# A change to a kernel

A Trainium2 kernel in raw Bass for eight cores. Each change is traced through the code before it is run; then its result is given, and at the end why.

## The inputs

From the reference program:

~~~python
D_MODEL = 1024
BATCH = 1
SEQ = 512
DEPTH = 1
MEM_LEN = 256
EPS = 1e-6
ROPE_THETA = 10000.0
HG_HEADS = 4
HG_DK = 128
HG_DV = 128
HG_WIDTH = HG_HEADS * HG_DK
HG_CHUNK = 64
DSA_HEADS = 8
DSA_Q_LORA = 256
DSA_KV_LORA = 128
DSA_NOPE = 64
DSA_ROPE = 32
DSA_VDIM = 64
DSA_WIDTH = DSA_HEADS * DSA_VDIM
IDX_HEADS = 8
IDX_DIM = 64
TOPK_MAX = 256
Q_BLOCK = 128
MEM_HEADS = 4
MEM_DH = 128
MEM_WIDTH = MEM_HEADS * MEM_DH
D_FF = 4 * D_MODEL
N_BRANCH = 3
IN_SPLITS = (HG_WIDTH, HG_WIDTH, HG_WIDTH, HG_WIDTH,
             DSA_Q_LORA, DSA_KV_LORA, DSA_ROPE, IDX_DIM, IDX_HEADS,
             MEM_WIDTH,
             N_BRANCH * D_MODEL)
IN_WIDTH = sum(IN_SPLITS)
kernel_name = 'hybrid_hgrn2_dsa_memxattn_block'
_drawn_inputs = setup_inputs
def setup_inputs(seed: int = 0) -> dict:
    key = jax.random.key(seed)
    ks = jax.random.split(key, 32)
    f32 = jnp.float32
    def nrm(k, shape, fan_in):
        return jax.random.normal(k, shape, f32) * fan_in ** -0.5
    def gain(k, shape):
        return 1.0 + 0.05 * jax.random.normal(k, shape, f32)
    L = DEPTH
    return {
        'x': jax.random.normal(ks[0], (BATCH, SEQ, D_MODEL), f32),
        'mem': jax.random.normal(ks[1], (BATCH, MEM_LEN, D_MODEL), f32),
        'attn_norm_w': gain(ks[2], (L, D_MODEL)),
        'w_in': nrm(ks[3], (L, D_MODEL, IN_WIDTH), D_MODEL),
        'hgrn_lower_bounds': 0.5 * jax.random.normal(ks[4], (L + 1, HG_WIDTH), f32),
        'hgrn_out_norm_w': gain(ks[5], (L, HG_WIDTH)),
        'dsa_q_norm_w': gain(ks[6], (L, DSA_Q_LORA)),
        'dsa_kv_norm_w': gain(ks[7], (L, DSA_KV_LORA)),
        'dsa_kidx_norm_w': gain(ks[8], (L, IDX_DIM)),
        'dsa_w_uq': nrm(ks[9], (L, DSA_Q_LORA, DSA_HEADS, DSA_NOPE), DSA_Q_LORA),
        'dsa_w_qr': nrm(ks[10], (L, DSA_Q_LORA, DSA_HEADS, DSA_ROPE), DSA_Q_LORA),
        'dsa_w_uk': nrm(ks[11], (L, DSA_HEADS, DSA_NOPE, DSA_KV_LORA), DSA_NOPE),
        'dsa_w_uv': nrm(ks[12], (L, DSA_HEADS, DSA_KV_LORA, DSA_VDIM), DSA_KV_LORA),
        'dsa_w_qidx': nrm(ks[13], (L, DSA_Q_LORA, IDX_HEADS, IDX_DIM), DSA_Q_LORA),
        'mem_norm_w': gain(ks[14], (L, D_MODEL)),
        'w_mem_kv': nrm(ks[15], (L, D_MODEL, 2 * MEM_WIDTH), D_MODEL),
        'w_br_hgrn': nrm(ks[16], (L, HG_WIDTH, D_MODEL), HG_WIDTH),
        'w_br_dsa': nrm(ks[17], (L, DSA_WIDTH, D_MODEL), DSA_WIDTH),
        'w_br_mem': nrm(ks[18], (L, MEM_WIDTH, D_MODEL), MEM_WIDTH),
        'w_out': nrm(ks[19], (L, D_MODEL, D_MODEL), D_MODEL),
        'mlp_norm_w': gain(ks[20], (L, D_MODEL)),
        'w_mlp_up': nrm(ks[21], (L, D_MODEL, D_FF), D_MODEL),
        'w_mlp_down': nrm(ks[22], (L, D_FF, D_MODEL), D_FF),
        'final_norm_w': gain(ks[23], (D_MODEL,)),
    }
def setup_inputs(seed=0):
    import zlib
    import numpy as np
    out = dict(_drawn_inputs(seed))
    spreads = {}
    factors = {'hgrn_out_norm_w': 15.557,
     'dsa_q_norm_w': 3.111,
     'dsa_kv_norm_w': 5.195,
     'dsa_kidx_norm_w': 3.577,
     'mem_norm_w': 8.0,
     'mlp_norm_w': 3.957}
    for name, (base, spread) in spreads.items():
        noise = np.random.default_rng([zlib.crc32(name.encode()), seed]).standard_normal(out[name].shape)
        drawn = base * np.exp(spread * noise) if base else spread * noise
        out[name] = __import__('jax').numpy.asarray(drawn.astype(out[name].dtype))
    for name, factor in factors.items():
        out[name] = (out[name] * factor).astype(out[name].dtype)
    return out
~~~

## The kernel

This version passes the check below. Parts that the changes do not touch are left out, as marked.

~~~python
from contextlib import ExitStack
import numpy as np
from concourse import mybir
CORES = 8
P = 128
D = 1024
T = 512
M = 256
Q = T // CORES
KT, TT, MT = D // P, T // P, M // P
EPS = 1e-6
H = 4
HP = H // 2
LEVELS = [32, 16, 8, 4, 2, 1]
NL = len(LEVELS)
DH = 8
JH = DH // 2
NOPE, ROPE, VD, LAT, QL, IDX = 64, 32, 64, 128, 256, 64
QK = IDX + ROPE
TOPK = 128
ROUNDS = TOPK // 8
SM = QL + DH + LAT + QK
# ... lines 23 to 27 left out
NEG = -1.0e30
TAKEN = -3.0e38
GROUPS = 4
N = 512
V_ATTN, V_MEM, V_MLP, V_LB = 0, KT, 2 * KT, 3 * KT
N_COLS = 3 * KT + 2 * H
R_Q, R_KV, R_KI, R_HG = 0, QL, QL + LAT, QL + LAT + IDX
# ... lines 35 to 44 stand in the diff
             ("PT", 0), ("mO",), ("PT", 1), ("pv", 0), ("PT", 2), ("pv", 1),
# ... lines 46 to 49 left out
UNITS_OF = {"sm": 1, "hf": 1, "proj": 2, "km": 1, "vm": 1, "mq": 2, "hqg": 4, "hv": 1, "gate": 4, "br": 2,
            "out": 4, "up": 4, "down": 4}
WIDTH_OF = {"sm": KT // 2 * SM, "proj": N_PROJ}
SPLIT = ("sm", "hf", "km", "vm", "hv")
SPREAD_OVER_TWO = {"sm": TT, "vm": MT, "hv": TT}
# ... lines 55 to 60 left out
SLOTS = 8
# ... lines 62 to 75 stand in the diff
        return [("qir",), ("qn",)]
# ... lines 77 to 81 left out
    for step in PE_ORDER:
        for key in banks_of(step):
# ... lines 84 to 90 left out
def last_bank(step):
    if step[0] == "pv":
        return ("pv",) if step[1] == JH - 1 else None
    if step[0] == "down":
        return ("down",) if step[1] == GROUPS - 1 else None
    if step[0] in SPREAD_OVER_TWO:
        return (step[0], SPREAD_OVER_TWO[step[0]] - 1) if step[1] == 1 else None
    return banks_of(step)[-1]
def unit_table():
    units, first, counted = [], {}, 0
    for step in PE_ORDER:
        first[step] = len(units)
        count = UNITS_OF.get(step[0], 0)
# ... lines 104 to 110 left out
def split_table(units):
    halves, counted = [], 0
    for n, (step, _, signal) in enumerate(units):
        if step[0] in ("hf", "km"):
            halves += [(n, 0, ("full", banks_of(step)[0])), (n, 1, signal)]
        elif step[0] in SPLIT:
# ... lines 117 to 123 stand in the diff
    UNITS, FIRST = unit_table()
    HALVES = split_table(UNITS)
    top = [-(-nc.sbuf_base // 32) * 32]
    def region(size):
        at = top[0]
        top[0] += -(-size // 32) * 32
        return at
    def place(name, shape, at=None, dt=f32):
        size = int(np.prod(shape[1:])) * 4
        return nc.alloc_sbuf_tensor_at(name, shape, dt, offset=region(size) if at is None else at)
    RING_AT = [region(UNIT * 4) for _ in range(SLOTS)]
    HI_AT = region(UNIT * 4)
# ... lines 136 to 144 left out
    col = place("col", [P, N_COLS])
    stat = place("stat", [P, 192])
    XH_AT, XL_AT = region(16384), region(16384)
    x_hi = place("x_hi", [P, KT, T], XH_AT, r32)
# ... lines 149 to 155 stand in the diff
    prob = place("prob", [P, JH, T], XS_AT)
# ... lines 157 to 163 stand in the diff
    mn_hi = place("mn_hi", [P, KT, M], MH_AT, r32)
    mn_lo = place("mn_lo", [P, KT, M], ML_AT, r32)
    lev = place("lev", [P, NL, H * Q], KV_AT)
    kmT = place("kmT", [P, H, M], KV_AT)
    vm = place("vm", [P, MT, H * P], KV_AT + 4096)
    lat = place("lat", [P, TT, NLAT])
    ckvT = place("ckvT", [P, T])
    kirT = place("kirT", [QK, T])
    cqT = place("cqT", [P, 2, Q])
    qiT = place("qiT", [QK, JH * P])
    qrT = place("qrT", [QK, JH * P])
    qnT = place("qnT", [P, JH * NOPE])
# ... lines 176 to 186 left out
    qr = place("qr", [P, JH, QK], QX_AT + 4096)
# ... lines 188 to 194 stand in the diff
    olatT = place("olatT", [P, JH * P], RELU_AT)
    final_row = place("final_row", [P, N], RELU_AT + 2048)
    WORK_AT, BIAS_AT = region(2048), region(2048)
    work = place("work", [P, T], WORK_AT)
    x_rb = place("x_rb", [P, T], BIAS_AT)
    bias = place("bias", [P, T], BIAS_AT)
    obT = place("obT", [P, JH, Q], BIAS_AT)
    HG_AT = region(13312)
# ... lines 203 to 209 left out
    mP = place("mP", [P, HP, M], HG_AT + 3072)
# ... lines 211 to 213 left out
    S = place("S", [P, H * P], HG_AT + 9216)
# ... lines 215 to 219 left out
    u = place("u", [P, 2, N], HG_AT + 6144)
# ... lines 221 to 227 stand in the diff
    gated = place("gated", [P, N], GATE_AT + 8192)
# ... lines 229 to 243 stand in the diff
        s = min((s for s in range(len(slots)) if now < until[s]), key=lambda s: (free_from[s], until[s]))
        slot_of.append(s)
        before.append(holder[s])
        holder[s], free_from[s] = signal, now + n / len(UNITS) / 2
    uses, turn_of = {}, []
    for s in slot_of:
        uses[s] = uses.get(s, 0) + 1
        turn_of.append(uses[s])
    ident, fold = cst[:, 0:P], cst[:, P:2 * P]
    st = [0]
    def stats(n):
        st[0] += n
        return stat[:, st[0] - n:st[0]]
# ... lines 257 to 263 stand in the diff
    lbx = stats(6 * H)
    c0, c1, c2, c3 = stats(H), stats(H), stats(H), stats(H)
    w_raw, w_idx = stats(DH), stats(JH)
    m_max, m_nb, m_sum, m_inv = stats(HP), stats(HP), stats(HP), stats(HP)
# ... lines 268 to 272 left out
        at = (h % HP) * P + (h // HP) * Q
# ... lines 274 to 277 left out
    with ctx:
        bank = [ctx.enter_context(nc.psum_tensor(f"bank{n}", [P, N], f32)) for n in range(BANKS)]
        def sem(name):
            return ctx.enter_context(nc.semaphore(name))
        bank_full = [sem(f"bank_full{n}") for n in range(BANKS)]
        bank_taken = [sem(f"bank_taken{n}") for n in range(BANKS)]
        slot_in = [sem(f"slot_in{s}") for s in range(len(slots))]
        unit_used, split_done, second_hi, second_split, half_used = (
# ... lines 286 to 299 stand in the diff
        f_ready, log_f_ready, summed, decayed, kd_ready = (
            sem("f_ready"), sem("log_f_ready"), sem("summed"), sem("decayed"), sem("kd_ready"))
        lev_diff, lev_exp, lev_ready, A_ready, qd_ready = (
            sem("lev_diff"), sem("lev_exp"), sem("lev_ready"), sem("A_ready"), sem("qd_ready"))
# ... lines 304 to 310 left out
        def full(e, key):
            n, fills, _, _ = TURN[key]
            e.wait_ge(bank_full[n], fills)
        def taken(e, key):
            n, _, _, after = TURN[key]
            e.wait_ge(bank_taken[n], after)
        def used(e, signal):
# ... lines 318 to 323 stand in the diff
            at, side, _ = HALVES[n]
            width = WIDTH_OF.get(UNITS[at][0][0], UNIT) // 2
            cs = slice(side * width, (side + 1) * width)
            return slots[slot_of[at]][:, cs], w_hi[n % 2][:, 0:width], w_lo[slot_of[at]][:, cs]
        def bank_of(key):
            return bank[TURN[key][0]]
        def take(instruction, key):
            instruction.then_inc(bank_taken[TURN[key][0]], 1)
        block = ctx.enter_context(nc.Block())
        @block.sync
        def _(sp):
            def load(n):
                s = slot_of[n]
                if before[n]:
# ... lines 338 to 355 stand in the diff
                    sp.dma_start(rk[:], rope_k.rearrange("p (t c) -> p t c", t=TT)).then_inc(const_in, 16)
                    sp.dma_start(rq[:], rope_q).then_inc(const_in, 16)
# ... lines 358 to 368 stand in the diff
                load(n)
            sp.wait_ge(res_ready, 1)
            sp.dma_start(out, res[:]).then_inc(stored, 16)
            sp.wait_ge(stored, 16)
        @block.gpsimd
        def _(pool):
            count = [0]
            def link(instruction):
                count[0] += 1
                instruction.then_inc(pool_step, 1)
                pool.wait_ge(pool_step, count[0])
# ... lines 380 to 394 stand in the diff
                    pool.tensor_tensor(lo, whole, hi.bitcast(f32), ALU.subtract).then_inc(split_done, 1)
                halves_split[0] += count
            def gates_of_forgetting(h):
                pool.wait_ge(forget_made, h + 1)
                pool.tensor_scalar(b[:, h, :], k[:, h, :], c1[:, h:h + 1], c0[:, h:h + 1], ALU.mult,
                                   ALU.add).then_inc(f_ready, 1)
                pool.wait_ge(f_ready, h + 1)
                link(pool.tensor_scalar(ko[:, own(h)], k[:, h, 0:Q], c3[:, h:h + 1], c2[:, h:h + 1], ALU.mult, ALU.add))
# ... lines 403 to 419 stand in the diff
            gates_of_forgetting(3)
# ... lines 421 to 427 left out
        def _(pe):
            def free(key):
                n, _, before_, _ = TURN[key]
                if before_:
                    pe.wait_ge(bank_taken[n], before_)
            def filled(instruction, key):
                instruction.then_inc(bank_full[TURN[key][0]], 1)
# ... lines 435 to 438 left out
            def tell(instruction, signal):
# ... lines 440 to 442 left out
                else:
                    instruction.then_inc(unit_used if kind == "used" else half_used, 1)
            def done_with(instruction, step, n):
                tell(instruction, UNITS[FIRST[step] + n][2])
# ... lines 447 to 456 stand in the diff
                pe.matmul(out_ap, l_hi, r_lo, start=False, stop=False)
# ... lines 458 to 493 left out
            def transposes(key, sources):
                free(key)
                for n, src in enumerate(sources):
                    rows_, width = src.shape[0], src.shape[1]
                    last = pe.transpose(bank_of(key)[0:width, n * rows_:(n + 1) * rows_], src, ident[0:rows_, 0:rows_])
                filled(last, key)
# ... lines 500 to 510 left out
            def sparse_out():
# ... lines 512 to 514 left out
                for h in range(DH):
                    c = (h % JH) * P + (h // JH) * Q
# ... lines 517 to 543 stand in the diff
                                c = SM_FROM if name == "sm" and t else 0
# ... lines 545 to 547 left out
                                if kx == KT - 1 and t < len(keys) - 1:
# ... lines 549 to 564 stand in the diff
                        free(key)
                        h_part, l_part, signal = split_weights(step, n)
# ... lines 567 to 754 left out
        def _(act):
            count = [0]
            def link(instruction):
                count[0] += 1
                instruction.then_inc(act_step, 1)
                act.wait_ge(act_step, count[0])
            def copy(dst, key, src=None, scale=1.0):
                full(act, key)
                take(act.activation(dst, bank_of(key)[:] if src is None else src, ACT.Copy, scale=scale), key)
            def root(dst, ms, done):
# ... lines 765 to 785 stand in the diff
                full(act, ("sm", t))
# ... lines 787 to 793 left out
            for t in range(TT):
                taken(act, ("sm", t))
                link(act.activation(junk_act[:, 0:LAT], lat[:, t, 0:LAT], ACT.Square, scale=LAT ** -0.5,
                                    accum_out=s_ms[:, 1 + t:2 + t]))
                link(act.activation(junk_act[:, 0:IDX], lat[:, t, LAT:LAT + IDX], ACT.Square, scale=IDX ** -0.5,
# ... lines 799 to 807 stand in the diff
                taken(act, ("hf", h))
                act.activation(k[:, h, :], k[:, h, :], ACT.Tanh, scale=0.5).then_inc(forget_made, 1)
# ... lines 810 to 819 left out
            gate_tanh(2)
# ... lines 821 to 826 stand in the diff
                full(act, ("sc", j))
# ... lines 828 to 843 left out
            copy(qT[:], ("qT",), bank_of(("qT",))[:, 0:H * Q])
# ... lines 845 to 852 stand in the diff
            gate_tanh(1)
# ... lines 854 to 866 left out
            copy(mqT[:], ("mqT",), bank_of(("mqT",))[:, 0:HP * P])
# ... lines 868 to 877 stand in the diff
                act.activation(prob[:, j, :], prob[:, j, :], ACT.Exp, bias=d_max[:, j:j + 1],
                               accum_out=d_sum[:, j:j + 1]).then_inc(d_exped, 1)
# ... lines 880 to 913 left out
        def _(dve):
            count = [0]
            def link(instruction):
                count[0] += 1
                instruction.then_inc(dve_step, 1)
                dve.wait_ge(dve_step, count[0])
            def refine(rs, ms):
                sq = newton[:, 0:rs.shape[-1]]
                link(dve.reciprocal(rs, rs))
                link(dve.tensor_tensor(sq, rs, rs, ALU.mult))
# ... lines 924 to 962 stand in the diff
            dve.wait_ge(s_root, 1)
            link(refine(s_rs, s_ms))
            dve.wait_ge(const_in, 80)
# ... lines 966 to 983 left out
            link(rotate(kir[:, :, 0:IDX], lat[:, :, LAT:LAT + IDX], rk[:, :, 0:IDX], rk[:, :, IDX:2 * IDX],
# ... lines 985 to 994 stand in the diff
# ... lines 995 to 1002 left out
                take(dve.tensor_tensor(k[:, h, :], bank_of(("hf", h))[:], x_rb[:], ALU.mult), ("hf", h))
# ... lines 1004 to 1050 left out
            for n, m in enumerate(LEVELS):
                pairs = bo[:].rearrange("p (n m) -> p n m", m=2 * m)
# ... lines 1053 to 1068 stand in the diff
            dve.wait_ge(lev_exp, 1)
# ... lines 1070 to 1088 left out
            def merge(br, first=False):
# ... lines 1090 to 1093 left out
                taken(dve, ("br", br))
# ... lines 1095 to 1105 stand in the diff
                     ("lg", j))
                taken(dve, ("lg", j))
                dve.tensor_reduce(d_max[:, j:j + 1], prob[:, j, :], axis=AX.X, op=ALU.max, negate=True).then_inc(d_maxed, 1)
# ... lines 1109 to 1119 left out
                last = dve.tensor_scalar(oc[:, j * P:(j + 1) * P], bank_of(("mO",))[:, j * P:(j + 1) * P], m_inv[:, j:j + 1],
                                         None, ALU.mult)
# ... lines 1122 to 1126 left out
            for n, side in enumerate(SIDES):
# ... lines 1128 to 1132 left out
                dve.tensor_tensor(merged[:, cs], merged[:, cs], gated[:, cs], ALU.add).then_inc(merged_ready, 1)
# ... lines 1134 to 1139 stand in the diff
                full(dve, key)
# ... lines 1141 to 1159 left out
    const = np.concatenate([s == t, s % Q == t % Q], axis=1).astype(np.float32)
    s, t = s[:Q], t[:, :Q]
    levmask = np.concatenate([(s // (2 * m) == t // (2 * m)) & (s % (2 * m) < m) & (t % (2 * m) >= m) for m in LEVELS]
                             + [s == t], axis=1).astype(np.float32)
    own = core * Q + np.arange(Q)
    place = np.concatenate([own, own[0] - (T - Q) + np.arange(T - Q)])
    seen = (place[None, :] >= 0) & (place[None, :] <= own[:, None])
    mask = np.where(np.concatenate([seen, seen]), 0.0, NEG).astype(np.float32)
# ... lines 1168 to 1174 left out
        return np.concatenate(out, axis=1).astype(np.float32)
    rope_k = table(np.maximum(place, 0)).reshape(TT, P, 2 * QK).transpose(1, 0, 2).reshape(P, TT * 2 * QK)
# ... lines 1177 to 1179 left out
    hq, hf, hv, hg, sm = (n * H * P for n in range(5))
# ... lines 1181 to 1195 left out
    proj = np.concatenate([np.concatenate([per_head[:, JH * s:JH * (s + 1)].reshape(QL, -1),
                                           a["dsa_w_uq"][0][:, JH * s:JH * (s + 1)].reshape(QL, -1)], axis=1)
                           for s in range(2)], axis=1)
    hqg = np.concatenate([w_in[:, c + s * hh:c + (s + 1) * hh] for s in range(2) for c in (hq, hg)], axis=1)
    br = {0: "w_br_hgrn", 1: "w_br_dsa", 2: "w_br_mem"}
    up, down = a["w_mlp_up"][0], a["w_mlp_down"][0]
    made = {}
    for step in PE_ORDER:
# ... lines 1204 to 1231 left out
    stream = np.zeros((len(units), P, UNIT), np.float32)
# ... lines 1233 to 1235 left out
def lay_out(inputs):
    a = {n: np.asarray(v) for n, v in inputs.items()}
    ukz = np.zeros((P, DH, LAT), np.float32)
    for h in range(DH):
        ukz[NOPE * (h % 2):NOPE * (h % 2 + 1), h] = a["dsa_w_uk"][0][h]
    cols = np.concatenate([a["attn_norm_w"].reshape(KT, P), a["mem_norm_w"].reshape(KT, P),
                           a["mlp_norm_w"].reshape(2, KT // 2, P).transpose(1, 0, 2).reshape(KT, P),
                           a["hgrn_lower_bounds"].reshape(2 * H, P)]).T
    def both(row):
# ... lines 1245 to 1251 stand in the diff
    maps = []
    for core in range(CORES):
        const, levmask, mask, rope_k, rope_q = shape_constants(core)
        own = tokens[core * Q:(core + 1) * Q]
# ... lines 1256 to 1265 stand in the diff
    from concourse.bass_utils import run_bass_kernel_spmd
    nc = bacc.Bacc("TRN2", target_bir_lowering=False, num_devices=CORES)
    maps = [{f"in_{n}": np.ascontiguousarray(m[n]) for n in ARGS} for m in lay_out(inputs)]
# ... lines 1269 to 1275 left out
~~~

## The check

Each version is built for the chip and then run in the instruction-level simulator with its race detector on. The run must end, and the outputs must be finite and agree with the reference within bounds. A version can fail by a data race, a semaphore race, a deadlock, NaN or inf, wrong values, a read of memory that it has not written, or a refusal by the build. The simulator fills memory that was never written with NaN and refuses most reads of bytes that still belong to an earlier tile.

## Change 1, to the kernel above

~~~diff
--- before.py
+++ after.py
@@ -35,10 +35,10 @@
 N_ROWS = R_HG + HP * P
 N_PROJ = 2 * JH * (QK + NOPE)
 UNIT = 2048
-PE_ORDER = ([("xT",), ("sm", 0), ("sm", 1), ("rs",), ("hf", 0), ("cqT",), ("ckvT",), ("proj",), ("kirT",),
-             ("gate", 2), ("hf", 1), ("qiT",), ("qrT",), ("qnT",)] +
+PE_ORDER = ([("sm", 0), ("sm", 1), ("rs",), ("hf", 0), ("cqT",), ("ckvT",), ("proj",), ("kirT",), ("mms",),
+             ("gate", 2), ("hf", 1), ("mrs",), ("qiT",), ("qrT",), ("qnT",)] +
             [("sc", j) for j in range(JH)] + [("hqg",), ("hv", 0), ("gate", 0), ("hv", 1), ("qT",)] +
-            [("kdT", t) for t in range(TT)] + [("memT", n) for n in range(4)] + [("gate", 1), ("S",)] +
+            [("kdT", t) for t in range(TT)] + [("gate", 1), ("S",)] +
             [("lev", h) for h in range(H)] +
             [("km", 0), ("o",), ("mq",), ("km", 1), ("oaT",), ("mqT",), ("qa", 0), ("qa", 1),
              ("vm", 0), ("br", 0), ("vm", 1), ("mL",), ("lg", 0), ("lg", 1), ("mP",), ("lg", 2), ("lg", 3),
@@ -62,14 +62,14 @@
 BANKS = 8
 def banks_of(step):
     name, at = step[0], step[1:]
+    if step == ("sm", 1):
+        return [("ms",)]
     if name in SPREAD_OVER_TWO:
         return [(name, t) for t in range(SPREAD_OVER_TWO[name])] if at[0] == 0 else []
     if step in WITHIN:
         return WITHIN[step]
     if step in BY_HALVES:
         return [step + (side,) for side in SIDES]
-    if name == "xT":
-        return [(name, kk) for kk in range(KT)]
     if name in ("hf", "km"):
         return [(name, 2 * at[0]), (name, 2 * at[0] + 1)]
     if name == "proj":
@@ -117,7 +117,7 @@
             counted += 1
             halves += [(n, 0, ("half", counted)), (n, 1, signal)]
     return halves
-def hybrid_block(nc, x, mem, stream, ukz, wuv, const, rope_k, rope_q, levmask, mask, cols, rows, final_rows, out):
+def hybrid_block(nc, x, xown, mem, stream, ukz, wuv, const, rope_k, rope_q, levmask, mask, cols, rows, final_rows, out):
     f32, r32 = mybir.dt.float32, mybir.dt.float32r
     ALU, ACT, AX = mybir.AluOpType, mybir.ActivationFunctionType, mybir.AxisListType
     TURN = bank_turns()
@@ -149,7 +149,8 @@
     x_lo = place("x_lo", [P, KT, T], XL_AT, r32)
     xq = place("xq", [P, KT, Q])
     XS_AT = region(16384)
-    xs = place("xs", [P, TT, D], XS_AT)
+    xr = place("xr", [P, KT, T], XS_AT)
+    msq = place("msq", [P, KT, M], XS_AT)
     b = place("b", [P, H, T], XS_AT)
     k = place("k", [P, H, T], XS_AT + 8192)
     kdT = place("kdT", [P, TT, H * P], XS_AT + 8192)
@@ -157,7 +158,11 @@
     uT = place("uT", [P, GROUPS, N], XS_AT)
     probT = place("probT", [P, JH, T], XS_AT + 8192)
     MEM_AT = region(8192)
-    memn = place("memn", [P, MT, D], MEM_AT)
+    sq = place("sq", [P, 4, T], MEM_AT)
+    memr = place("memr", [P, KT, M], MEM_AT)
+    MSUM_AT = region(M * 4)
+    msum = place("msum", [P, M], MSUM_AT)
+    m_rb = place("m_rb", [P, M], MSUM_AT)
     V_AT = region(8192)
     v = place("v", [P, TT, H * P], V_AT)
     MH_AT, ML_AT, KV_AT, FREE_AT = XH_AT, XH_AT + 8192, XL_AT, XL_AT + 8192
@@ -188,7 +193,9 @@
     qn = place("qn", [P, JH * NOPE], QX_AT + 5632)
     uk = place("uk", [P, DH * LAT], QX_AT)
     uv = place("uv", [P, DH * VD], QX_AT + 4096)
-    xo = place("xo", [P, N])
+    XO_AT = region(N * 4)
+    xo = place("xo", [P, N], XO_AT)
+    xsum = place("xsum", [P, T], XO_AT)
     RELU_AT = region(4096)
     relu = place("relu", [P, 2, T], RELU_AT)
     Am = place("Am", [Q, 2, (NL + 1) * Q], RELU_AT)
@@ -221,7 +228,6 @@
     res = place("res", [P, N], HG_AT + 10240)
     GATE_AT = region(6 * N * 4)
     junk_act = place("junk_act", [P, D], GATE_AT)
-    junk_dve = place("junk_dve", [P, D], GATE_AT + 4096)
     gate = {br: place(f"gate{br}", [P, N], GATE_AT + n * N * 4) for n, br in enumerate((2, 0, 1))}
     levk = place("levk", [P, NL, H * Q], GATE_AT + 6144)
     merged = place("merged", [P, N], GATE_AT + 6144)
@@ -229,15 +235,18 @@
     mgT = place("mgT", [P, N], GATE_AT + 10240)
     if top[0] > nc.sbuf_top:
         raise ValueError(f"{top[0] - nc.sbuf_top} bytes too many")
-    extra = [(("hv", TT - 1), FREE_AT), (("vm", MT - 1), MH_AT), (("vm", MT - 1), ML_AT), (("vm", MT - 1), HI_AT),
-             (("mO",), KV_AT), (("memT", 3), MEM_AT), (("o",), V_AT), (("pv",), XS_AT + 8192)]
-    early = [(None, V_AT, ("hv", 0)), (None, HG_AT, ("sc", 0)), (("qn",), GATE_AT + N * 4, ("gate", 0))]
-    places = ([(None, at, None) for at in RING_AT] + [(key, at, None) for key, at in extra] + early)
-    slots = [place(f"slot{n}", [P, UNIT], at) for n, (_, at, _) in enumerate(places)]
-    w_lo = [place(f"w_lo{n}", [P, UNIT], at, r32) for n, (_, at, _) in enumerate(places)]
-    holder = [("full", key) if key else None for key, _, _ in places]
-    free_from = [max(i for i, step in enumerate(PE_ORDER) if last_bank(step) == key) if key else 0 for key, _, _ in places]
-    until = [PE_ORDER.index(step) if step else len(PE_ORDER) for _, _, step in places]
+    extra = [(("full", ("hv", TT - 1)), FREE_AT, ("hv", 1)), (("full", ("vm", MT - 1)), MH_AT, ("vm", 1)),
+             (("full", ("vm", MT - 1)), ML_AT, ("vm", 1)), (("full", ("vm", MT - 1)), HI_AT, ("vm", 1)),
+             (("full", ("mO",)), KV_AT, ("mO",)), (("mem", KT), MEM_AT, ("gate", 1)), (("full", ("o",)), V_AT, ("o",)),
+             (("full", ("pv",)), XS_AT + 8192, ("pv", JH - 1))]
+    early = [(None, V_AT, None, ("hv", 0)), (None, HG_AT, None, ("sc", 0)),
+             (("full", ("qn",)), GATE_AT + N * 4, ("proj",), ("gate", 0))]
+    places = [(None, at, None, None) for at in RING_AT] + [spot + (None,) for spot in extra] + early
+    slots = [place(f"slot{n}", [P, UNIT], spot[1]) for n, spot in enumerate(places)]
+    w_lo = [place(f"w_lo{n}", [P, UNIT], spot[1], r32) for n, spot in enumerate(places)]
+    holder = [spot[0] for spot in places]
+    free_from = [PE_ORDER.index(spot[2]) if spot[2] else 0 for spot in places]
+    until = [PE_ORDER.index(spot[3]) if spot[3] else len(PE_ORDER) for spot in places]
     slot_of, before = [], []
     for n, (step, _, signal) in enumerate(UNITS):
         now = PE_ORDER.index(step)
@@ -257,7 +266,7 @@
     eps, eps_4, one, tick = stats(1), stats(1), stats(1), stats(1)
     x_ms, x_rs, x_rq, x_rh = stats(TT), stats(TT), stats(1), stats(1)
     b_last = stats(H)
-    m_ms, m_rs = stats(MT), stats(MT)
+    m_ms, m_rs, m_half = stats(MT), stats(MT), stats(MT)
     s_ms, s_rs = stats(9), stats(9)
     o_ms, o_rs = stats(HP), stats(HP)
     newton = stats(12)
@@ -286,14 +295,15 @@
             sem("unit_used"), sem("split_done"), sem("second_hi"), sem("second_split"), sem("half_used"))
         x_hi_made, xq_made, mn_hi_made, own_scales_made, forget_made = (
             sem("x_hi_made"), sem("xq_made"), sem("mn_hi_made"), sem("own_scales_made"), sem("forget_made"))
-        x_in = [[sem(f"x_in{side}_{t}") for t in range(TT)] for side in range(2)]
-        mem_in, ident_in, first_half_in, first_in, const_in, uk_in, uv_in, final_in = (
-            sem("mem_in"), sem("ident_in"), sem("first_half_in"), sem("first_in"),
-            sem("const_in"), sem("uk_in"), sem("uv_in"), sem("final_in"))
+        x_in = [sem(f"x_in{c}") for c in range(KT // 2)]
+        first_half_in = [sem("first_half_in0"), sem("first_half_in1")]
+        mem_in, ident_in, first_in, const_in, uk_in, uv_in, xo_in, final_in = (
+            sem("mem_in"), sem("ident_in"), sem("first_in"),
+            sem("const_in"), sem("uk_in"), sem("uv_in"), sem("xo_in"), sem("final_in"))
         dve_step, act_step, pool_step = sem("dve_step"), sem("act_step"), sem("pool_step")
-        eps_set, x_even_squared, x_odd_squared, x_root, x_rstd = (
-            sem("eps_set"), sem("x_even_squared"), sem("x_odd_squared"), sem("x_root"), sem("x_rstd"))
-        m_squared, m_root, m_rstd, m_scaled = sem("m_squared"), sem("m_root"), sem("m_rstd"), sem("m_scaled")
+        eps_set, x_lo_made, x_squared, x_summed, x_root, x_rstd = (
+            sem("eps_set"), sem("x_lo_made"), sem("x_squared"), sem("x_summed"), sem("x_root"), sem("x_rstd"))
+        m_squared, m_summed, m_rstd, mn_lo_made = sem("m_squared"), sem("m_summed"), sem("m_rstd"), sem("mn_lo_made")
         sqrt_loaded, lb_diff, lb_exp, lb_ready = sem("sqrt_loaded"), sem("lb_diff"), sem("lb_exp"), sem("lb_ready")
         s_root, lat_normed, keys_roped, cq_normed = sem("s_root"), sem("lat_normed"), sem("keys_roped"), sem("cq_normed")
         q_roped, relu_used = sem("q_roped"), sem("relu_used")
@@ -318,6 +328,8 @@
             kind, what = signal
             if kind == "full":
                 full(e, what)
+            elif kind == "mem":
+                e.wait_ge(mn_lo_made, what)
             else:
                 e.wait_ge(unit_used if kind == "used" else half_used, what)
         def half_parts(n):
@@ -338,18 +350,16 @@
                     used(sp, before[n])
                 step, _, _ = UNITS[n]
                 width = WIDTH_OF.get(step[0], UNIT)
-                at = width // 2 if n == 0 else 0
-                sp.dma_start(slots[s][:, at:width], stream[n][:, at:width]).then_inc(slot_in[s], 16)
+                sp.dma_start(slots[s][:, 0:width], stream[n][:, 0:width]).then_inc(slot_in[s], 16)
+            sp.dma_start(col[:], cols).then_inc(first_in, 16)
+            for c in range(KT // 2):
+                sp.dma_start(xr[:, 2 * c:2 * c + 2, :], x[c].rearrange("p (k t) -> p k t", k=2)).then_inc(x_in[c], 16)
+                n, width = c // 2, WIDTH_OF["sm"] // 2
+                cs = slice(c % 2 * width, (c % 2 + 1) * width)
+                sp.dma_start(slots[slot_of[n]][:, cs], stream[n][:, cs]).then_inc(
+                    slot_in[slot_of[n]] if c % 2 else first_half_in[n], 16)
             sp.dma_start(cst[:], const).then_inc(ident_in, 16)
-            sp.dma_start(col[:], cols).then_inc(first_in, 16)
-            for side in range(2):
-                cs = slice(side * N, (side + 1) * N)
-                for t in range(TT):
-                    sp.dma_start(xs[:, t, cs], x[t * P:(t + 1) * P, cs]).then_inc(x_in[side][t], 16)
-                if side == 0:
-                    sp.dma_start(slots[slot_of[0]][:, 0:WIDTH_OF["sm"] // 2],
-                                 stream[0][:, 0:WIDTH_OF["sm"] // 2]).then_inc(first_half_in, 16)
-            for n in range(len(UNITS)):
+            for n in range(2, len(UNITS)):
                 step, at, _ = UNITS[n]
                 if at == 0 and step == ("hf", 0):
                     sp.dma_start(row[:], rows).then_inc(const_in, 16)
@@ -358,11 +368,14 @@
                     sp.dma_start(causal[:], mask).then_inc(const_in, 16)
                     sp.dma_start(lmask[:], levmask).then_inc(const_in, 16)
                 if at == 0 and step == ("proj",):
-                    sp.dma_start(memn[:], mem.rearrange("(n p) d -> p n d", p=P)).then_inc(mem_in, 16)
+                    sp.wait_ge(x_summed, KT - 1)
+                    sp.dma_start(memr[:], mem.rearrange("p (k m) -> p k m", k=KT)).then_inc(mem_in, 16)
                 if at == 0 and step == ("km", 0):
                     full(sp, ("qnT",))
                     sp.dma_start(uk[:], ukz).then_inc(uk_in, 16)
                     sp.dma_start(uv[:], wuv).then_inc(uv_in, 16)
+                    full(sp, ("ms",))
+                    sp.dma_start(xo[:], xown).then_inc(xo_in, 16)
                 if at == 0 and step == ("up", 2):
                     full(sp, ("o",))
                     sp.dma_start(final_row[:], final_rows).then_inc(final_in, 16)
@@ -380,15 +393,12 @@
             halves_split = [0]
             def split(count):
                 for n in range(halves_split[0], halves_split[0] + count):
-                    if n == 1:
+                    if n in (0, 2):
                         continue
                     at = HALVES[n][0]
                     slot = slot_of[at]
                     whole, hi, lo = half_parts(n)
-                    if n == 0:
-                        pool.wait_ge(first_half_in, 16)
-                    else:
-                        pool.wait_ge(slot_in[slot], 16 * turn_of[at])
+                    pool.wait_ge(slot_in[slot], 16 * turn_of[at])
                     if n >= 2:
                         used(pool, HALVES[n - 2][2])
                     link(pool.tensor_scalar(hi, whole, 1.0, 1.0, ALU.mult, ALU.mult))
@@ -403,17 +413,19 @@
                 link(pool.tensor_scalar(k[:, h, Q:T], k[:, h, Q:T], c3[:, h:h + 1], c2[:, h:h + 1], ALU.mult, ALU.add))
             link(pool.memset(qi[:, :, IDX:QK], 0.0))
             link(pool.memset(qr[:, :, 0:IDX], 0.0))
+            link(pool.memset(m_half, -0.5))
             split(2)
             split(4)
-            for kk in range(KT):
-                taken(pool, ("xT", kk))
+            pool.wait_ge(x_lo_made, KT)
             pool.tensor_tensor(xq[:], x_hi[:, :, 0:Q].bitcast(f32), x_lo[:, :, 0:Q].bitcast(f32), ALU.add).then_inc(xq_made, 1)
-            pool.wait_ge(m_rstd, 1)
-            for mt in range(MT):
-                pool.tensor_scalar(memn[:, mt, :], memn[:, mt, :], m_rs[:, mt:mt + 1], 1.0, ALU.mult,
-                                   ALU.mult).then_inc(m_scaled, 1)
+            pool.wait_ge(m_squared, 1)
+            link(pool.tensor_tensor(msq[:, 0:4, :], msq[:, 0:4, :], msq[:, 4:8, :], ALU.add))
+            link(pool.tensor_tensor(msq[:, 0:2, :], msq[:, 0:2, :], msq[:, 2:4, :], ALU.add))
+            pool.tensor_tensor(msum[:], msq[:, 0, :], msq[:, 1, :], ALU.add).then_inc(m_summed, 1)
+            split(2)
+            taken(pool, ("mms",))
+            pool.tensor_tensor(m_rs, m_ms, m_half, ALU.pow).then_inc(m_rstd, 1)
             pool.wait_ge(lb_ready, 1)
-            split(2)
             gates_of_forgetting(0)
             gates_of_forgetting(1)
             gates_of_forgetting(2)
@@ -447,10 +459,10 @@
             def split_weights(step, side):
                 at = FIRST[step]
                 n = [half_[:2] for half_ in HALVES].index((at, side))
-                if n == 1:
-                    pe.wait_ge(second_split, 1)
+                if n in (0, 2):
+                    pe.wait_ge(second_split, n // 2 + 1)
                 else:
-                    pe.wait_ge(split_done, n if n else 1)
+                    pe.wait_ge(split_done, max(n - 1, 1))
                 return half_parts(n)[1:] + (HALVES[n][2],)
             def three(out_ap, l_hi, l_lo, r_hi, r_lo, first, last):
                 pe.matmul(out_ap, l_hi, r_hi, start=first, stop=False)
@@ -517,27 +529,26 @@
                     last = pe.matmul(bank_of(("ob",))[VD * (h % 2):VD * (h % 2 + 1), (h // 2) * Q:(h // 2 + 1) * Q],
                                      uv[:, h * VD:(h + 1) * VD], olatT[:, c:c + Q], start=True, stop=True)
                 filled(last, ("ob",))
+            def sums_of_squares(key, summed_, count, squares, n):
+                pe.wait_ge(summed_, count)
+                free(key)
+                for t in range(n):
+                    last = pe.matmul(bank_of(key)[:, t:t + 1], squares[:, t * P:(t + 1) * P], one, start=True, stop=True)
+                filled(last, key)
             for step in PE_ORDER:
                 name, at = step[0], step[1:]
-                if name == "xT":
-                    pe.wait_ge(ident_in, 16)
-                    for side, t, i in ((side, t, i) for side in range(2) for t in range(TT) for i in range(KT // 2)):
-                        kk = side * KT // 2 + i
-                        if i == 0:
-                            pe.wait_ge(x_in[side][t], 16)
-                        last = pe.transpose(bank_of(("xT", kk))[:, t * P:(t + 1) * P], xs[:, t, kk * P:(kk + 1) * P], ident)
-                        if t == TT - 1:
-                            filled(last, ("xT", kk))
-                elif name in SPREAD_OVER_TWO:
+                if name in SPREAD_OVER_TWO:
                     keys = [(name, t) for t in range(SPREAD_OVER_TWO[name])]
                     hi, lo = (mn_hi, mn_lo) if name == "vm" else (x_hi, x_lo)
                     width, per = (SM if name == "sm" else N), KT // 4
                     for side in range(2):
+                        if step == ("sm", 1) and side == 1:
+                            sums_of_squares(("ms",), x_summed, KT - 1, xsum, TT)
                         h_part, l_part, signal = split_weights(step, side)
                         for kk in range(per):
                             kx = (at[0] * 2 + side) * per + kk
                             if name == "sm":
-                                taken(pe, ("xT", kx))
+                                pe.wait_ge(x_lo_made, kx + 1)
                             for t, key in enumerate(keys):
                                 if kx == 0:
                                     free(key)
@@ -549,16 +560,17 @@
                                     filled(last, key)
                         tell(last, signal)
                 elif name == "rs":
+                    pe.wait_ge(ident_in, 16)
                     pe.wait_ge(x_rstd, 1)
                     transposes(step, [x_rs[:, t:t + 1].to_broadcast([P, P]) for t in range(TT)])
-                elif name == "memT":
-                    pe.wait_ge(m_scaled, MT)
-                    transposes(step, [memn[:, mt, kk * P:(kk + 1) * P] for kk in (2 * at[0], 2 * at[0] + 1)
-                                      for mt in range(MT)])
+                elif name == "mms":
+                    sums_of_squares(step, m_summed, 1, msum, MT)
+                elif name == "mrs":
+                    pe.wait_ge(m_rstd, 1)
+                    transposes(step, [m_rs[:, mt:mt + 1].to_broadcast([P, P]) for mt in range(MT)])
                 elif name in ("hf", "km"):
                     if name == "km" and at[0] == 0:
-                        for n in range(4):
-                            taken(pe, ("memT", n))
+                        pe.wait_ge(mn_lo_made, KT)
                     hi, lo, width = (x_hi, x_lo, T) if name == "hf" else (mn_hi, mn_lo, M)
                     for n in range(2):
                         key = (name, 2 * at[0] + n)
@@ -765,21 +777,23 @@
                 act.activation(dst, ms, ACT.Sqrt, bias=eps).then_inc(done, 1)
             act.wait_ge(eps_set, 1)
             act.activation(tick, eps, ACT.Sqrt).then_inc(sqrt_loaded, 1)
-            def square(dst, src, done):
-                act.activation(junk_act[:], src, ACT.Square, scale=D ** -0.5, accum_out=dst).then_inc(done, 1)
             act.wait_ge(first_in, 16)
-            for kk in range(KT):
-                if kk == KT // 2:
-                    act.wait_ge(slot_in[slot_of[0]], 16)
-                    whole, hi, _ = half_parts(1)
+            for c in range(KT // 2):
+                act.wait_ge(x_in[c], 16)
+                for kk in (2 * c, 2 * c + 1):
+                    act.activation(x_hi[:, kk, :], xr[:, kk, :], ACT.Copy,
+                                   scale=col[:, V_ATTN + kk:V_ATTN + kk + 1]).then_inc(x_hi_made, 1)
+                if c % 2 == 0:
+                    act.wait_ge(first_half_in[c // 2], 16)
+                    if c:
+                        used(act, HALVES[0][2])
+                    whole, hi, _ = half_parts(c)
                     act.activation(hi, whole, ACT.Copy).then_inc(second_hi, 1)
-                full(act, ("xT", kk))
-                act.activation(x_hi[:, kk, :], bank_of(("xT", kk))[:], ACT.Copy,
-                               scale=col[:, V_ATTN + kk:V_ATTN + kk + 1]).then_inc(x_hi_made, 1)
-            for n, t in enumerate((0, 2)):
-                square(x_ms[:, t:t + 1], xs[:, t, :], x_even_squared)
-                act.wait_ge(x_even_squared, n + 1)
-            act.wait_ge(x_odd_squared, 2)
+                for kk in (2 * c, 2 * c + 1):
+                    if kk >= 4:
+                        act.wait_ge(x_summed, max(kk - 4, 1))
+                    act.activation(sq[:, kk % 4, :], xr[:, kk, :], ACT.Square).then_inc(x_squared, 1)
+            taken(act, ("ms",))
             root(x_rs, x_ms, x_root)
             act.wait_ge(x_rstd, 1)
             for t in range(TT):
@@ -799,9 +813,8 @@
                                     accum_out=s_ms[:, 1 + TT + t:2 + TT + t]))
             root(s_rs, s_ms, s_root)
             act.wait_ge(mem_in, 16)
-            square(m_ms[:, 0:1], memn[:, 0, :], m_squared)
-            act.wait_ge(m_squared, 2)
-            root(m_rs, m_ms, m_root)
+            act.wait_ge(x_lo_made, KT)
+            act.activation(msq[:], memr[:], ACT.Square).then_inc(m_squared, 1)
             act.wait_ge(lb_diff, 1)
             act.activation(lbx[:, 3 * H:5 * H], lbx[:, H:3 * H], ACT.Exp).then_inc(lb_exp, 1)
             def forget_tanh(h):
@@ -821,6 +834,7 @@
             copy(qiT[:], ("qiT",), bank_of(("qiT",))[0:QK, :])
             copy(qrT[:], ("qrT",), bank_of(("qrT",))[0:QK, :])
             copy(qnT[:], ("qnT",), bank_of(("qnT",))[:, 0:2 * P])
+            copy(m_rb[:], ("mrs",), bank_of(("mrs",))[:, 0:M])
             forget_tanh(2)
             forget_tanh(3)
             for j in range(JH):
@@ -845,8 +859,7 @@
             for t in range(TT):
                 copy(kdT[:, t, :], ("kdT", t))
             for kk in range(KT):
-                full(act, ("memT", kk // 2))
-                act.activation(mn_hi[:, kk, :], bank_of(("memT", kk // 2))[:, kk % 2 * M:(kk % 2 + 1) * M], ACT.Copy,
+                act.activation(mn_hi[:, kk, :], memr[:, kk, :], ACT.Copy,
                                scale=col[:, V_MEM + kk:V_MEM + kk + 1]).then_inc(mn_hi_made, 1)
             act.wait_ge(lev_diff, 1)
             act.activation(lev[:], lev[:], ACT.Exp).then_inc(lev_exp, 1)
@@ -868,10 +881,10 @@
             copy(qaT[:, :, 0:Q], ("qa", 0), bank_of(("qa", 0))[:].rearrange("p (j t) -> p j t", j=JH)[:, :, 0:Q])
             copy(qaT[:, :, Q:P], ("qa", 1), bank_of(("qa", 1))[:].rearrange("p (j t) -> p j t", j=JH)[:, :, Q:P])
             for mt in range(MT):
-                copy(vm[:, mt, :], ("vm", mt))
+                copy(vm[:, mt, :], ("vm", mt), scale=m_rs[:, mt:mt + 1])
             act.wait_ge(m_maxed, 1)
             for j in range(HP):
-                act.activation(mP[:, j, :], bank_of(("mL",))[:, j * M:(j + 1) * M], ACT.Exp, bias=m_nb[:, j:j + 1],
+                act.activation(mP[:, j, :], mP[:, j, :], ACT.Exp, bias=m_nb[:, j:j + 1],
                                scale=MEM_SCALE, accum_out=m_sum[:, j:j + 1]).then_inc(m_exped, 1)
             for j in range(JH):
                 act.wait_ge(d_maxed, j + 1)
@@ -924,39 +937,39 @@
                 link(dve.scalar_tensor_tensor(sq, ms, EPS, sq, ALU.add, ALU.mult))
                 link(dve.tensor_scalar(sq, sq, -0.5, 1.5, ALU.mult, ALU.add))
                 return dve.tensor_tensor(rs, rs, sq, ALU.mult)
-            def square(dst, src, junk, done):
-                dve.tensor_tensor_reduce(out=junk, in0=src, in1=src, scale=1.0 / D, scalar=0.0, op0=ALU.mult,
-                                         op1=ALU.add, accum_out=dst).then_inc(done, 1)
             link(dve.memset(one, 1.0))
             link(dve.memset(s_ms, 1.0))
             link(dve.memset(eps_4, 4.0 * EPS))
             dve.memset(eps, EPS).then_inc(eps_set, 1)
-            for kk in range(KT):
-                if kk == KT // 2:
-                    dve.wait_ge(second_hi, 1)
-                    whole, hi, lo = half_parts(1)
+            dve.wait_ge(first_in, 16)
+            for c in range(KT // 2):
+                for kk in (2 * c, 2 * c + 1):
+                    dve.wait_ge(x_hi_made, kk + 1)
+                    dve.scalar_tensor_tensor(x_lo[:, kk, :], xr[:, kk, :], col[:, V_ATTN + kk:V_ATTN + kk + 1],
+                                             x_hi[:, kk, :].bitcast(f32), ALU.mult, ALU.subtract).then_inc(x_lo_made, 1)
+                if c % 2 == 0:
+                    dve.wait_ge(second_hi, c // 2 + 1)
+                    whole, hi, lo = half_parts(c)
                     dve.tensor_tensor(lo, whole, hi.bitcast(f32), ALU.subtract).then_inc(second_split, 1)
-                dve.wait_ge(x_hi_made, kk + 1)
-                take(dve.scalar_tensor_tensor(x_lo[:, kk, :], bank_of(("xT", kk))[:], col[:, V_ATTN + kk:V_ATTN + kk + 1],
-                                              x_hi[:, kk, :].bitcast(f32), ALU.mult, ALU.subtract), ("xT", kk))
-            for n, t in enumerate((1, 3)):
-                square(x_ms[:, t:t + 1], xs[:, t, :], junk_dve[:], x_odd_squared)
-                dve.wait_ge(x_odd_squared, n + 1)
+                for kk in (2 * c, 2 * c + 1):
+                    dve.wait_ge(x_squared, kk + 1)
+                    if kk > 1:
+                        dve.wait_ge(x_summed, kk - 1)
+                    if kk:
+                        dve.tensor_tensor(xsum[:], sq[:, 0, :] if kk == 1 else xsum[:], sq[:, kk % 4, :],
+                                          ALU.add).then_inc(x_summed, 1)
+            full(dve, ("ms",))
+            take(dve.tensor_scalar(x_ms, bank_of(("ms",))[:, 0:TT], 1.0 / D, None, ALU.mult), ("ms",))
             dve.wait_ge(x_root, 1)
             refine(x_rs, x_ms).then_inc(x_rstd, 1)
             dve.wait_ge(x_rstd, 1)
             link(dve.tensor_copy(x_rq[0:Q, :], x_rs[0:Q, 0:1]))
             link(dve.tensor_copy(x_rq[Q:P, :], x_rs[0:Q, 0:1]))
             dve.tensor_scalar(x_rh, x_rq, 0.5, None, ALU.mult).then_inc(own_scales_made, 1)
-            for side in range(2):
-                link(dve.tensor_copy(xo[side * Q:(side + 1) * Q, :], xs[0:Q, 0, side * N:(side + 1) * N]))
-            dve.wait_ge(first_in, 16)
             a0, a1 = col[:, V_LB:V_LB + H], col[:, V_LB + H:V_LB + 2 * H]
             link(dve.tensor_tensor(lbx[:, 0:H], a0, a1, ALU.max))
             link(dve.tensor_tensor(lbx[:, H:2 * H], a0, lbx[:, 0:H], ALU.subtract))
             dve.tensor_tensor(lbx[:, 2 * H:3 * H], a1, lbx[:, 0:H], ALU.subtract).then_inc(lb_diff, 1)
-            dve.wait_ge(mem_in, 16)
-            square(m_ms[:, 1:2], memn[:, 1, :], junk_dve[:], m_squared)
             taken(dve, ("sm", 0))
             link(dve.tensor_scalar(w_idx[0:Q, :], w_raw[0:Q, 0:JH], DH ** -0.5, None, ALU.mult))
             link(dve.tensor_scalar(w_idx[Q:P, :], w_raw[0:Q, JH:DH], DH ** -0.5, None, ALU.mult))
@@ -985,10 +998,10 @@
                         parts(tmp1, TT, IDX), parts(tmp2, TT, IDX)))
             rotate(kir[:, :, IDX:QK], lat[:, :, LAT + IDX:NLAT], rk[:, :, 2 * IDX:2 * IDX + ROPE],
                    rk[:, :, 2 * IDX + ROPE:2 * QK], parts(tmp1, TT, ROPE), parts(tmp2, TT, ROPE)).then_inc(keys_roped, 1)
-            dve.wait_ge(m_root, 1)
-            refine(m_rs, m_ms).then_inc(m_rstd, 1)
             full(dve, ("kirT",))
             take(dve.tensor_copy(kirT[:], bank_of(("kirT",))[0:QK, :]), ("kirT",))
+            full(dve, ("mms",))
+            take(dve.tensor_scalar(m_ms, bank_of(("mms",))[:, 0:MT], 1.0 / D, EPS, ALU.mult, ALU.add), ("mms",))
             dve.wait_ge(lb_exp, 1)
             e0, e1, total = lbx[:, 3 * H:4 * H], lbx[:, 4 * H:5 * H], lbx[:, 5 * H:6 * H]
             link(dve.tensor_tensor(total, e0, e1, ALU.add))
@@ -1053,16 +1066,10 @@
                 ref = pairs[:, :, m - 1:m].to_broadcast([P, H * Q // (2 * m), 2 * m])
                 link(dve.tensor_tensor(lev[:, n, :].rearrange("p (n m) -> p n m", m=2 * m), pairs, ref, ALU.subtract))
             dve.scalar_tensor_tensor(lev[:], lev[:], -1.0, lev[:], ALU.mult, ALU.min).then_inc(lev_diff, 1)
-            for n in range(4):
-                dve.wait_ge(mn_hi_made, 2 * n + 2)
-                for i in range(2):
-                    kk = 2 * n + i
-                    last = dve.scalar_tensor_tensor(mn_lo[:, kk, :], bank_of(("memT", n))[:, i * M:(i + 1) * M],
-                                                    col[:, V_MEM + kk:V_MEM + kk + 1], mn_hi[:, kk, :].bitcast(f32),
-                                                    ALU.mult, ALU.subtract)
-                    if i == 0:
-                        link(last)
-                take(last, ("memT", n))
+            for kk in range(KT):
+                dve.wait_ge(mn_hi_made, kk + 1)
+                dve.scalar_tensor_tensor(mn_lo[:, kk, :], memr[:, kk, :], col[:, V_MEM + kk:V_MEM + kk + 1],
+                                         mn_hi[:, kk, :].bitcast(f32), ALU.mult, ALU.subtract).then_inc(mn_lo_made, 1)
             taken(dve, ("qT",))
             dve.wait_ge(decayed, 1)
             dve.tensor_tensor(qd[:], qT[:], eb[:], ALU.mult).then_inc(qd_ready, 1)
@@ -1095,11 +1102,13 @@
                 return None if first else dve.tensor_tensor(merged[:], merged[:], gated[:], ALU.add)
             merge(0, True)
             full(dve, ("mL",))
-            link(dve.tensor_reduce(m_max, bank_of(("mL",))[:].rearrange("p (j m) -> p j m", j=HP), axis=AX.X, op=ALU.max))
+            take(dve.tensor_tensor(mP[:], bank_of(("mL",))[:].rearrange("p (j m) -> p j m", j=HP),
+                                   m_rb[:].unsqueeze(1).to_broadcast([P, HP, M]), ALU.mult), ("mL",))
+            taken(dve, ("mL",))
+            link(dve.tensor_reduce(m_max, mP[:], axis=AX.X, op=ALU.max))
             dve.tensor_scalar(m_nb, m_max, -MEM_SCALE, None, ALU.mult).then_inc(m_maxed, 1)
             dve.wait_ge(m_exped, HP)
             link(dve.reciprocal(m_inv, m_sum))
-            take(dve.memset(newton[:, 0:1], 0.0), ("mL",))
             def sparse_max(j):
                 full(dve, ("lg", j))
                 take(dve.scalar_tensor_tensor(prob[:, j, :], bank_of(("lg", j))[:], DSA_SCALE, bias[:], ALU.mult, ALU.add),
@@ -1134,6 +1143,7 @@
             for n, side in enumerate(SIDES):
                 key, cs = ("out", side), slice(n * N // 2, (n + 1) * N // 2)
                 full(dve, key)
+                dve.wait_ge(xo_in, 16)
                 take(dve.tensor_tensor(h1[:, cs], xo[:, cs], bank_of(key)[:, 0:N // 2], ALU.add), key)
                 key = ("hT", side)
                 weight = col[:, V_MLP + n * HP * 2:V_MLP + (n + 1) * HP * 2].unsqueeze(2).to_broadcast([P, 2 * HP, Q])
@@ -1245,7 +1255,7 @@
         return np.repeat(row.reshape(2, -1), Q, axis=0)
     rows = np.concatenate([np.repeat(np.concatenate([a["dsa_q_norm_w"], a["dsa_kv_norm_w"], a["dsa_kidx_norm_w"]], axis=1),
                                      P, axis=0), both(a["hgrn_out_norm_w"])], axis=1)
-    shared = {"mem": a["mem"][0], "stream": weight_units(a), "ukz": ukz.reshape(P, DH * LAT),
+    shared = {"mem": a["mem"][0].T.reshape(KT, P, M).transpose(1, 0, 2).reshape(P, KT * M), "stream": weight_units(a), "ukz": ukz.reshape(P, DH * LAT),
               "wuv": a["dsa_w_uv"][0].transpose(1, 0, 2).reshape(LAT, DH * VD), "cols": cols, "rows": rows,
               "final_rows": both(a["final_norm_w"])}
     tokens = a["x"][0]
@@ -1256,10 +1266,12 @@
         x = np.zeros((T, D), np.float32)
         x[0:Q] = own
         x[T - core * Q:T] = tokens[0:core * Q]
-        maps.append(shared | {"x": x, "const": const,
+        turned = x.T.reshape(KT // 2, 2, P, T).transpose(0, 2, 1, 3).reshape(KT // 2, P, 2 * T)
+        packed = np.concatenate([own[:, 0:N], own[:, N:D]], axis=0)
+        maps.append(shared | {"x": turned, "xown": packed, "const": const,
                               "rope_k": rope_k, "rope_q": rope_q, "levmask": levmask, "mask": mask})
     return maps
-ARGS = ["x", "mem", "stream", "ukz", "wuv", "const", "rope_k", "rope_q", "levmask", "mask", "cols", "rows",
+ARGS = ["x", "xown", "mem", "stream", "ukz", "wuv", "const", "rope_k", "rope_q", "levmask", "mask", "cols", "rows",
         "final_rows"]
 def kernel(**inputs):
     import concourse.bacc as bacc
~~~

### Trace

1. The diff, hunk by hunk.
- `PE_ORDER`/`banks_of`: `xT` and `memT` go; `mms`, `mrs` and bank key `ms` (returned for `("sm", 1)`) come in.
- Signature: `xown` is added.
- Placement: `xr` and `msq` at XS_AT, `sq` and `memr` at MEM_AT, `msum` and `m_rb` in a new 1024-byte region, `xsum` over `xo`; `junk_dve` goes.
- Slot table: explicit (signal, address, free-from, until), with `("mem", KT)` for MEM_AT.
- Stats: `m_half`. Semaphores: `x_lo_made`, `x_squared`, `x_summed`, `m_summed`, `mn_lo_made`, `xo_in`, two `first_half_in`, four `x_in`.
- SP: x arrives transposed, interleaved with the halves of units 0 and 1; mem and xo loads change.
- Pool: halves 0 and 2 are skipped; memory-square sums and `pow` are added.
- PE: `sums_of_squares`, waits on `x_lo_made`, `mms`, `mrs`.
- ACT: x_hi from SBUF, squares, `m_rb` copy, scaled `vm`, in-place exp on `mP`.
- DVE: x_lo, running sum, `m_ms`, mn_lo, `mP` product, `xo_in`.
- Host: transposed x and mem, packed own rows.

2. Host layout. `x.T.reshape(4, 2, P, T).transpose(0, 2, 1, 3)` gives [c, p, k, t], feature c·256+k·128+p. The DMA puts it in `xr[:, 2c+k, :]`, which matches `V_ATTN + kk`. Mem becomes [p, k, m], matching `memr`. `packed` is [128, 512], with own columns 0..511 on partitions 0..63 and the rest on 64..127: the removed `tensor_copy` pair gave the same. ARGS and the signature list the new name in the same position.

3. Weight halves 0..3. Unit 0 is halves 0 and 1, unit 1 is halves 2 and 3. SP: c=0 increments `first_half_in[0]`, c=1 `slot_in` of unit 0, c=2 `first_half_in[1]`, c=3 `slot_in` of unit 1. Later loads begin at n=2. Does the count fit? Pool makes halves 1, 3, 4, 5, giving `split_done` 1, 2, 3, 4. PE waits `max(n - 1, 1)`: n=1 gives 1, n=3 gives 2, n=4 gives 3. Half 0 waits `second_split` 1 and half 2 waits 2. All match.

4. `w_hi[0]` is shared by halves 0, 2 and 4. ACT at c=2 runs `used(act, HALVES[0][2])`, that is ("half", 1), told by PE after half 0. Could this deadlock? PE half 0 needs `second_split` 1 and `x_lo_made` 2, both made by DVE in c=0 from ACT's c=0 work. Nothing later is needed. Half 4 on Pool waits HALVES[2]. The reuse is ordered.

5. Square ring. ACT writes `sq[:, kk % 4]`; for kk=4 it waits `x_summed` 1, kk=5 also 1, kk=6 2, kk=7 3. Sum number s reads `sq[s % 4]`, and sum 1 reads entries 0 and 1 together. So entries 0 and 1 are free at 1, entry 2 at 2, entry 3 at 3. DVE waits `x_squared` kk+1, and `x_summed` kk−1 before updating `xsum` in place: kk=2 waits 1, kk=7 waits 6. DVE's c=1 work reaches 3 before ACT's kk=6, 7 need it. The final value is 7, equal to KT−1 on PE and SP.

6. The `ms` matmuls. Operands are `xsum[:, t*P:(t+1)*P]` [128,128] and `one` [128,1], both fp32; the output is one PSUM column. `one` is set by a linked DVE memset long before `x_summed`. Each column uses `start=True, stop=True`. The Trainium skill on PSUM says `first_mm` clears bits, not data, over the bank, so earlier columns keep their data and nothing accumulates onto them. The open `sm` groups sit under other keys, assigned before `ms` and not yet taken; the body of `bank_turns` is left out. `last_bank(("sm", 1))` still returns ("sm", 3), because it tests SPREAD_OVER_TWO first. DVE takes `ms` after `full`, scaling by 1/D; ACT waits for the take before the root.

7. Does the wait inside `sm` 1 lock? `x_summed` 7 needs ACT and DVE through c=3, which need only `half_used` 1 from PE. It does not.

8. MEM_AT. `memr` is loaded after `x_summed` 7, so every `sq` entry is written and read; 8·256·4 = 8192 bytes fills the region. The SP wait sits at proj, after hf 0 loads, and needs no later weight.

9. XS_AT. ACT writes `msq` (8192 bytes) over xr's first half. DVE's reads are covered by `x_lo_made` 8; ACT's own by `taken(act, ("ms",))`, which follows `x_squared` 8. `b` overwrites `msq` only on Pool after `taken(pool, ("mms",))`, which follows PE after `m_summed`. `k` lies over xr's second half: DVE has finished x_lo, and all squares were waited on. Pool's two folds are linked; the third reads rows 0 and 1.

10. Memory scale. PE `mms` gives two columns from `msum`; DVE writes `m_ms` = sum/D + EPS; Pool waits for that take and computes `m_rs = m_ms ** m_half`, with `m_half` = −0.5 from a linked memset. All operands are SBUF [128, 2], legal memory for GpSimd. The Trainium skill does not say whether `pow` is accepted by GpSimd `tensor_tensor`; this remains a residual doubt. The result is 1/rms.

11. Cycle test around `mms`. PE needs `m_squared` from ACT, which comes after `s_root` in ACT's order and needs `mem_in` and `x_lo_made` 8. Pool does its `split(2)` (halves 6, 7) after the sums and before `taken(mms)`; PE reaches hf 1 after `mms`. Half 6 needs hf 0 full, already before `mms`. DVE takes `kirT`, then `mms`, and only then `lb_exp` and the hf banks. Would gate 2 or hf 1 need a hf 0 bank? Those come after `mms`, so DVE is past its wait. Some evacuations of this stretch are left out.

12. `m_rb` overwrites `msum` after `mrs` is full, after the `mms` matmuls. The broadcast transpose gives `m_rb[j, m] = rs[m]`. ACT's copy follows qnT, although PE fills `mrs` before qiT; no printed wait before `sc` on ACT depends on the order.

13. mn_hi now lacks the `memT` wait. What keeps it off live `x_hi` at the same address? ACT's preceding `copy(kdT[:, t, :], ("kdT", t))` waits for the kdT banks, later in PE_ORDER than hv 1, and the skill page on TensorE states that matmuls complete in program order. Pool's xq read precedes hqg through xq_made only in left-out lines; but Pool's forgetting gates come later than xq and feed the kdT chain. mn_lo waits `mn_hi_made` kk+1 each time, 8 at the last.

14. Slot over `memr`: it holds until `mn_lo_made` 8, so both readers are done. ACT's square read is covered through `m_squared`. Free-from is gate 1; a unit picks the smallest free-from, so earlier units prefer ring slots, and the mn_lo chain rests on steps before gate 1.

15. Attention over mem. Keys are unscaled, so DVE forms `mP = mL * m_rb` (one PSUM input, one SBUF), takes the bank, reduces, and sets `m_nb`; ACT exponentiates in place after `m_maxed`. `vm` gets `scale=m_rs[:, mt:mt + 1]`, tokens on partitions. Algebra holds. `mP`'s neighbours in HG_AT are partly left out; the old write also came only after `full(mL)`, with ACT's qaT and vm copies in front.

16. `xsum` and `xo` share bytes. SP waits `full(ms)` before loading `xo`, and DVE waits `xo_in` 16 before adding. `ident_in` is now waited at `rs`, before the first transpose. SBUF grows by 1024 bytes; the total cannot be formed. The printed stats leave room in 192.

17. Weighing. No wait count, alias or formula fails. The riskiest new access is `msq` written over `xr`, closed by `act.wait_ge(x_lo_made, KT)` with `taken(act, ("ms",))`. Residual risks are the Pool `pow`, the left-out HG_AT aliases and the space total. The forecast is a pass.

Verdict before the run: it passes the check (chance of passing: 80 in 100).

### Result

The version failed with a data race.

~~~text
RaceCondition: Single-core race (core 0)
WRITE(slot17_155) without proper synchronization with prior op WRITE(slot17_155) that updates first_half_in0 to 16, but this WRITE only waited on first_half_in0 >= 0. Both are SDMA packets (numbered per (queue, engine) ring, over the whole run, in the order their producers registered them): prior is packets on HWDGE queue of SP (qSPDynamicHW) engines 0,1,2,3,4,5,6,7,8,9,10,11,12,13,14,15 (#2 on engine 0); current is packets on HWDGE queue of SP (qSPDynamicHW) engines 0,1,2,3,4,5,6,7,8,9,10,11,12,13,14,15 (#6 on engine 0): same ring (engine 0), but no packet from #2 up to (not including) #6 car [cut]
Prior Instruction I-181 :  SP DMACopy out=[dt.float32@slot17_155_set:[[2048, 128], [1, 976]]] in=[dt.float32@in_stream_set:[[2048, 128], [1, 976]]] queue=qSPDynamicHW mode=Copy oob_is_err=True cce_op=AluOpType.bypass single_packet=False ant_dge_precooked=True  update:S[first_half_in0]+=16
Current Instruction I-185 :  SP DMACopy out=[dt.float32@slot17_155_set:[[2048, 128], [1, 976]]] in=[dt.float32@in_stream_set+262144:[[2048, 128], [1, 976]]] queue=qSPDynamicHW mode=Copy oob_is_err=True cce_op=AluOpType.bypass single_packet=False ant_dge_precooked=True  update:S[first_half_in1]+=16
~~~

## Trying a fix

The message, cut at its end, names two SP DMAs into `slot17_155`: I-181 (prior) reads `in_stream` at 0 and raises `first_half_in0`; I-185 (current) reads it at 262144 = 128·2048, unit 1, and raises `first_half_in1`. Both units therefore got slot 17, the early place at HG_AT. Removing `xT` moved `("sm", 0)` to index 0. Unit 0 picks slot 17 by key (0, index of `("sc", 0)`), and the printed update sets its free_from to 0 + 0/len(UNITS)/2 = 0. Unit 1 meets the same smallest key and picks it again, while its printed loads never wait on `before`. Before the change, `now` was 1. The repair must make any used slot sort after an unused one; offsetting n by one does that at the allocator, and restores V_AT for unit 1.

~~~diff
--- before.py
+++ after.py
@@ -254,5 +254,5 @@
         slot_of.append(s)
         before.append(holder[s])
-        holder[s], free_from[s] = signal, now + n / len(UNITS) / 2
+        holder[s], free_from[s] = signal, now + (n + 1) / len(UNITS) / 2
     uses, turn_of = {}, []
     for s in slot_of:
~~~

Unit 0 leaves slot 17 with a positive free_from, so unit 1 takes slot 16 at V_AT and both early loads hit fresh bytes. The fraction stays at most one half, so no other comparison changes side, and no space is added. Later units follow the shifted table. What may still show are faults that this race hid: the Pool `pow`, the new DVE write of `mP` over left-out HG_AT neighbours, or bank turns around `ms`. These doubts weigh less than the clean waits. Chance of passing: 77 in 100.

The patched version passed the check.

The run confirms that separate slots for units 0 and 1 end the race, and that nothing hidden behind it fails the check; the patched version was not run on a chip. The patch cures the fault, adds no wait line and gives up no part of the change. "The repair must make any used slot sort after an unused one" is too wide. The offset does that only against unused slots whose `free_from` is 0. The `extra` places and the early place at `GATE_AT + N * 4` start above 0, and a slot last used at an earlier step still sorts before them.

## Why change 1 failed

The slot loop takes the smallest `(free_from[s], until[s])`, and a used slot moves back only if its new `free_from` exceeds 0, which the printed formula does not give when `now` and `n` are both 0. Before the change, unit 1 also went through `load(n)`, whose `used(sp, before[n])` orders any reuse; the new prologue skips it.

A chip could be harmed: the Trainium skill on DMA says that two DMAs on one queue are not ordered in their writes. Even in order, unit 1 can overwrite unit 0's weights, or the `w_lo` at that address, before their use (not run).

The trace in hindsight. Step 3 went wrong. It took "`slot_in` of unit 0" and "`slot_in` of unit 1" as separate slots and matched only the semaphore counts, never running the slot loop for n = 0 and 1. Step 14 even stated half of the rule, "a unit picks the smallest free-from", but applied it only to `MEM_AT`. Its inference "so earlier units prefer ring slots" fails for unit 0: on a tie the smaller `until` wins, so an early place goes before the ring.

Step 17's "No wait count, alias or formula fails" is therefore false. Under the shared slot, `turn_of` for unit 1 is 2, so Pool's wait on half 3 is for 32, which the loads at c=1 and c=3 together reach; matching the counts could not show the fault. Step 10's doubt about Pool `pow` is settled for the check only: the patched version keeps that line and passes.

To carry over. When a change reorders the first steps or moves buffer loads out of the helper that waits for reuse, run the slot allocator by hand for those loads, ties included, and confirm that they get different slots or keep the reuse wait.
